# Transformer block with FFNs, bidirectional mLSTM heads, Fourier mixing and context states

A Trainium2 kernel in Tile, and a series of changes to it. Each change is traced through the code, then its result is given.

The kernel runs one block over 1024 sequence tokens and 256 context tokens: feed-forward layers, four mLSTM heads, a Fourier mixing path and a merge. `wunit` streams weights in and splits each into a rounded F32R part and a remainder, and `mm3` sums three TensorE products in PSUM, from where ScalarE and VectorE evacuate and activate. Every buffer is a tile of a tag with a fixed number of slots, listed in `SLOTS` for the main SBUF tags, with four `mm` and two `aux` slots in PSUM; the scheduler orders the engines by the tiles they share. Secondary work is written as generators in `self.bg`, which `tick` advances from inside the matmul loops and `drain` finishes. The order in which tiles of one tag are first written is therefore set by this interleaving.

## The inputs

The reference program's inputs, by name, type and shape:

~~~text
x: float32 [1, 1024, 1024]
c: float32 [1, 1024]
ctx: float32 [1, 256, 1024]
c_ctx: float32 [1024]
w_ada: float32 [1, 1024, 9216]
b_ada: float32 [1, 9216]
norm_g: float32 [1, 6, 1024]
w13_a: float32 [1, 1024, 5632]
w2_a: float32 [1, 2816, 1024]
w_in: float32 [1, 1024, 6672]
b_in: float32 [1, 6672]
conv_w: float32 [1, 3, 2048]
conv_b: float32 [1, 2048]
head_g: float32 [1, 1024]
w_four: float32 [1, 512, 1024]
w_mproj: float32 [1, 1024, 1024]
w_out: float32 [1, 1024, 1024]
w13_b: float32 [1, 1024, 5632]
w2_b: float32 [1, 2816, 1024]
~~~

## The kernel

This version passes the check below. Parts that the changes do not touch are left out, as marked.

~~~python
import math
from collections import deque
from contextlib import ExitStack
import numpy as np
import concourse.bass as bass
import concourse.tile as tile
from concourse import mybir
F32 = mybir.dt.float32
F32R = mybir.dt.float32r
AF = mybir.ActivationFunctionType
ALU = mybir.AluOpType
P = 128
D = 1024
ND = D // P
SEQ = 1024
CTX = 256
TB = 512
NB = SEQ // TB
FF = 2816
NF = FF // P
HEADS = 4
DH = 256
NCH = SEQ // P
NCC = CTX // P
EPS = 1e-6
C_Q, C_K, C_V, C_O, C_G, C_BR = 512, 1536, 2560, 3584, 4608, 4624
SLOT = 514
NEG = -1.0e30
class Kernel:
    def __init__(self, tc, es, a, out):
        self.tc, self.nc, self.a, self.out = tc, tc.nc, a, out
        pool = lambda name, **kw: es.enter_context(tc.tile_pool(name=name, bufs=1, **kw))
        self.sb = pool("sb")
        self.ps = pool("ps", space=bass.MemoryType.PSUM)
        self.dr = pool("dr", space=bass.MemoryType.DRAM)
        self.n = 0
        self.bg = deque()
        self.ahead = deque()
        self.rate = 1.0
        self.credit = 0.0
    def tick(self, part):
        self.credit = min(self.credit + self.rate * part, 8.0)
        while self.bg and self.credit >= 1.0:
            try:
                next(self.bg[0])
                self.credit -= 1.0
            except StopIteration:
                self.bg.popleft()
    def drain(self):
        while self.bg:
            for _ in self.bg.popleft():
                pass
    def later(self, *gens, rate=1.0):
        self.bg.extend(gens)
        self.rate = rate
    def name(self, s):
        self.n += 1
        return f"{s}_{self.n}"
    def const(self, shape, name, dt=F32):
        return self.sb.tile(shape, dt, tag=name, name=name)
    SLOTS = {"u": 16, "g": 36, "st": 4, "m": 4, "o": 8, "t": 3, "b": 2, "rb": 2, "acc": 1, "ld": 2, "wa": 2}
    def slot(self, tag, dt=F32, shape=None):
        t = self.sb.tile([P, SLOT], dt, tag=tag, bufs=self.SLOTS[tag], name=self.name(tag))
        return t if shape is None else t[:, :shape]
    def s512(self, tag, dt=F32):
        return self.slot(tag, dt)[:, :TB]
    def mm(self):
        return self.ps.tile([P, TB], F32, tag="mm", bufs=4, name=self.name("mm"))
    def aux(self, tag="aux"):
        return self.ps.tile([P, TB], F32, tag=tag, bufs=2, name=self.name(tag))
    def gslot(self, f):
        return self.s512("g" if f < 18 else "st" if f < 20 else "m", F32R)
    def scratch(self, shape, name):
        return self.dr.tile(shape, F32, tag=name, name=name)
    def small(self, shape, name, bufs=2, dt=F32):
        return self.sb.tile(shape, dt, tag=name, bufs=bufs, name=self.name(name))
    def wload(self, srcs):
        raw = self.sb.tile([P, 1024], F32, tag="wr", bufs=3, name=self.name("wr"))
        a = srcs[0].shape[1]
        o = 0
        for x in srcs:
            b = x.shape[2]
            self.nc.sync.dma_start(raw[:, : a * sum(y.shape[2] for y in srcs)].rearrange(
                "p (a b) -> p a b", a=a)[:, :, o : o + b], x)
            o += b
        return raw
    def wunit(self, src):
        nc = self.nc
        srcs = src if isinstance(src, list) else [src]
        a = srcs[0].shape[1]
        bs = [x.shape[2] for x in srcs]
        raw = self.ahead.popleft() if self.ahead else self.wload(srcs)
        hi = self.sb.tile([P, 1024], F32R, tag="wh", bufs=3, name=self.name("wh"))
        lo = self.sb.tile([P, 1024], F32R, tag="wl", bufs=3, name=self.name("wl"))
        rv, hv, lv = (t[:, : a * sum(bs)].rearrange("p (a b) -> p a b", a=a) for t in (raw, hi, lo))
        nc.scalar.copy(hv, rv)
        nc.vector.tensor_tensor(lv, rv, hv.bitcast(F32), op=ALU.subtract)
        return hv, lv
    def split_act(self, hi, lo, src):
        self.nc.scalar.copy(hi, src)
        self.nc.vector.tensor_tensor(lo, src, hi.bitcast(F32), op=ALU.subtract)
    def mm3(self, out, st, mv, first, last):
        sh, sl = st
        mh, ml = mv
        mul = self.nc.tensor.matmul
        mul(out, sh, mh, start=first, stop=False)
        mul(out, sh, ml, start=False, stop=False)
        mul(out, sl, mh, start=False, stop=last)
    def setup(self):
# ... lines 110 to 121 left out
        nc.gpsimd.memset(self.mhalf, -0.5)
        def rows(parts, n, name, eng):
            t = self.s512("ld")
            r0 = 0
# ... lines 126 to 214 left out
    def ada_cols(self, row, streams, ch, hf):
        nc = self.nc
        pc = self.aux()
        for d in range(4):
            nc.tensor.transpose(pc[:, 2 * d : 2 * d + 2], row[:2, d * P : (d + 1) * P], self.ident[:2, :2])
        j = slice(ch * 8 + hf * 4, ch * 8 + hf * 4 + 4)
        pv = pc[:, :8].rearrange("p (d s) -> p d s", s=2)
        for s in streams:
            nc.vector.tensor_tensor(self.ada[s][:, j], pv[:, :, s], self.b_ada[:, j], op=ALU.add)
    def pre(self, s, i, halves=(0, 1)):
        nc = self.nc
        key = ("pre", s, i)
        if key not in self.sgl:
            self.sgl[key] = self.const([P, ND], f"pre{s}{i}")
        t = self.sgl[key]
        ada, g = self.ada[s], self.norm_g
        o, n = 4 * halves[0], 4 * len(halves)
        nc.vector.scalar_tensor_tensor(
            t[:, o : o + n], ada[:, (3 * i + 1) * 8 + o : (3 * i + 1) * 8 + o + n], 1.0,
            g[:, 2 * i * 8 + o : 2 * i * 8 + o + n], op0=ALU.add, op1=ALU.mult)
        return t, ada[:, 3 * i * 8 : 3 * i * 8 + 8]
    def post(self, s, i):
        nc = self.nc
        t = self.const([P, ND], f"post{s}{i}")
        nc.vector.scalar_tensor_tensor(
            t, self.ada[s][:, (3 * i + 2) * 8 : (3 * i + 3) * 8], 1.0 if i == 1 else 0.5,
            self.norm_g[:, (2 * i + 1) * 8 : (2 * i + 2) * 8], op0=ALU.mult, op1=ALU.mult)
        return t
    def rstd_of(self, ssq, n, width, name=None):
        nc = self.nc
        t = self.small([P, 16], "rs_t", bufs=4)
        nc.vector.tensor_scalar(t[:, :n], ssq, 1.0 / width, EPS, op0=ALU.mult, op1=ALU.add)
        r = self.const([P, n], name) if name else self.small([P, 16], "rs_r", bufs=4)[:, :n]
        nc.gpsimd.tensor_tensor(r, t[:, :n], self.mhalf[:, :n], op=ALU.pow)
        return r
    def rows_bcast(self, rstd, n):
        pt = self.aux()
        for j in range(n):
            self.nc.tensor.matmul(pt[:, j * P : (j + 1) * P], rstd[:, j : j + 1].to_broadcast([P, P]), self.ident,
                                  start=True, stop=True)
        return pt[:, : n * P]
    def sumsq(self, tiles, T, out, name=None):
        nc = self.nc
        acc = self.slot("acc")[:, :T]
        for d in range(ND):
            if d == 0:
                nc.scalar.activation(acc, tiles[d], AF.Square)
            else:
                sq = self.slot("b")[:, :T]
                nc.scalar.activation(sq, tiles[d], AF.Square)
                nc.vector.tensor_tensor(acc, acc, sq, op=ALU.add)
            yield
        n = T // P
        pt = self.aux()
        for j in range(n):
            nc.tensor.matmul(pt[:, j : j + 1], acc[:, j * P : (j + 1) * P], self.ones, start=True, stop=True)
        out.append(self.rstd_of(pt[:, :n], n, D, name))
    def load_x(self, src, T, name, out, keep=False):
        nc = self.nc
        n = T // P
        xT = self.scratch([D, T], f"xT_{name}")
        ssq = self.small([P, 16], "x_ssq")
        tiles = [self.slot("o")[:, :T] for _ in range(ND)] if keep else []
        for j0 in range(0, n, 2):
            xs = {}
            for j in range(2):
                for hf in range(2):
                    x = xs[j, hf] = self.s512("g" if keep else "o")
                    r = (j0 + j) * P
                    nc.sync.dma_start(x, src[r : r + P, hf * TB : (hf + 1) * TB])
                    junk = self.s512("b")
                    q = 2 * (j0 + j) + hf
                    nc.scalar.activation(junk, x, AF.Square, accum_out=ssq[:, q : q + 1])
                yield
            for d0 in range(0, ND, 2):
                pt = self.aux("qc" if d0 % 4 else "aux")
                for i in range(2):
                    for j in range(2):
                        o = i * 256 + j * P
                        c = ((d0 + i) % 4) * P
                        nc.tensor.transpose(pt[:, o : o + P], xs[j, d0 // 4][:, c : c + P], self.ident)
                pv = pt.rearrange("p (i t) -> p i t", i=2)
                tok = slice(j0 * P, (j0 + 2) * P)
                if keep:
                    for i in range(2):
                        nc.scalar.copy(tiles[d0 + i][:, tok], pv[:, i, :])
                else:
                    o = self.s512("o")
                    nc.scalar.copy(o, pt)
                    nc.gpsimd.dma_start(xT[d0 * P : (d0 + 2) * P, tok].rearrange("(i p) t -> p i t", p=P),
                                        o.rearrange("p (i t) -> p i t", i=2))
                yield
        tot = self.small([P, 16], "x_tot")
        sv = ssq[:, : 2 * n].rearrange("p (j h) -> p j h", h=2)
        nc.vector.tensor_tensor(tot[:, :n], sv[:, :, 0], sv[:, :, 1], op=ALU.add)
        out += [xT, self.rstd_of(tot[:, :n], n, D, f"rx_{name}"), tiles]
    def spill(self, scr, tiles):
        for d, t in enumerate(tiles):
            self.nc.sync.dma_start(scr[d * P : (d + 1) * P, :], t)
            yield
    def prenorm(self, tiles, rstd, T, s, i, u, stages=None):
        nc = self.nc
        hi, lo = u
# ... lines 318 to 333 left out
    def reload(self, scr, T, c0=0):
        def f(d):
            t = self.slot("ld")[:, :T]
            self.nc.gpsimd.dma_start(t, scr[d * P : (d + 1) * P, c0 : c0 + T])
            return t
        return f
    def new_u(self, tag="u"):
        hs = [self.s512(tag, F32R) for _ in range(ND)]
        ls = [self.s512(tag, F32R) for _ in range(ND)]
        return hs, ls
    def ffn_in(self, w13, uh, ul):
# ... lines 345 to 347 left out
        for f in range(NF):
            ab = []
            for col in (f * P, FF + f * P):
                ww = self.wunit(w[:, :, col : col + P])
                pt = self.mm()
                for k in range(ND):
                    self.tick(1 / 8)
                    self.mm3(pt, (ww[0][:, k, :], ww[1][:, k, :]), (uh[k], ul[k]), k == 0, k == ND - 1)
                ab.append(pt)
            sil = self.s512("t")
            nc.scalar.activation(sil, ab[0], AF.Silu)
            nc.vector.tensor_tensor(sil, ab[1], sil, op=ALU.mult)
            gh, gl = self.gslot(f), self.gslot(f)
            self.split_act(gh, gl, sil)
            g.append((gh, gl))
        return g
    def proj_out(self, w2, g):
# ... lines 365 to 367 left out
        for dp in range(ND // 2):
# ... lines 369 to 377 left out
            for j in range(2):
                o = self.s512("o")
                self.nc.scalar.copy(o, pd[j])
                res.append(o)
        return res
    def gain(self, s, i):
        if ("post", s, i) not in self.sgl:
            self.sgl["post", s, i] = self.post(s, i)
        return self.sgl["post", s, i]
    def residual(self, o, T, s, i, base, scr=None, c0=0, r=None, name=None):
        nc = self.nc
        q = []
        yield from self.sumsq(o, T, q)
        sg = self.gain(s, i)
        pt = self.rows_bcast(q[0], T // P)
        rb = self.slot("rb")[:, :T]
        nc.scalar.copy(rb, pt)
        for d in range(ND):
            b = base(d)
            yield
            nc.vector.tensor_tensor(o[d], o[d], rb, op=ALU.mult)
            nc.vector.scalar_tensor_tensor(o[d], o[d], sg[:, d : d + 1], b, op0=ALU.mult, op1=ALU.add)
            if scr is not None:
                nc.gpsimd.dma_start(scr[d * P : (d + 1) * P, c0 : c0 + T], o[d])
        if r is not None:
            yield from self.sumsq(o, T, r, name)
    def ffn_ctx_in(self, w13, uh, ul):
        nc = self.nc
        w = w13.rearrange("(k p) c -> p k c", p=P)
        g = []
        for c in range(6):
            wid = 512 if c < 5 else 256
            if c < 5:
                halves = [[self.mm(), self.mm()], [self.mm(), self.mm()]]
            else:
                halves = [[self.mm(), self.mm()]]
            for k0 in range(0, ND, 2):
                cols = [h * FF + c * 512 for h in range(2)]
                wk = w[:, k0 : k0 + 2, :]
                if c < 5:
                    units = [wk[:, :, o : o + 512] for o in cols]
                else:
                    units = [[wk[:, :, o : o + 256] for o in cols]]
                for h, src in enumerate(units):
                    ww = self.wunit(src)
                    for kk in range(2):
                        k = k0 + kk
                        self.tick(1 / 2)
                        for tt in range(2):
                            s = slice(tt * P, (tt + 1) * P)
                            self.mm3(halves[h][tt], (uh[k][:, s], ul[k][:, s]), (ww[0][:, kk, :], ww[1][:, kk, :]),
                                     k == 0, k == ND - 1)
            gt = []
            for tt in range(2):
                pa = halves[0][tt][:, :wid]
                pb = halves[1][tt][:, :wid] if c < 5 else halves[0][tt][:, 256:512]
                sil = self.s512("t")
                nc.scalar.activation(sil[:, :wid], pa, AF.Silu)
                nc.vector.tensor_tensor(sil[:, :wid], pb, sil[:, :wid], op=ALU.mult)
                gt.append(sil)
            for f2 in range(wid // 256):
                pt = self.aux()
                for i in range(2):
                    for tt in range(2):
                        o = i * 256 + tt * P
                        s = (2 * f2 + i) * P
                        nc.tensor.transpose(pt[:, o : o + P], gt[tt][:, s : s + P], self.ident)
                tag = "uuuuggssmmw"[len(g) // 2]
                tag = {"u": "u", "g": "g", "s": "st", "m": "m", "w": "wa"}[tag]
                gh, gl = self.s512(tag, F32R), self.s512(tag, F32R)
                self.split_act(gh, gl, pt)
                for i in range(2):
                    g.append((gh[:, i * 256 : (i + 1) * 256], gl[:, i * 256 : (i + 1) * 256]))
        return g
    def ffn_ctx_out(self, w2, g):
        nc = self.nc
        w = w2.rearrange("(k p) c -> p k c", p=P)
        pd = [[self.mm(), self.mm()], [self.mm(), self.mm()]]
        for k in range(NF):
            wh, wl = self.wunit(w[:, k : k + 1, :])
            self.tick(1)
            for tt in range(2):
                s = slice(tt * P, (tt + 1) * P)
                for h in range(2):
                    c = slice(h * TB, (h + 1) * TB)
                    self.mm3(pd[tt][h], (g[k][0][:, s], g[k][1][:, s]), (wh[:, 0, c], wl[:, 0, c]),
                             k == 0, k == NF - 1)
        ssq = self.small([P, 16], "x_ssq")
        os = []
        for tt in range(2):
            for h in range(2):
                o = self.s512("o")
                nc.vector.tensor_copy(o, pd[tt][h])
                junk = self.s512("b")
                nc.scalar.activation(junk, o, AF.Square, accum_out=ssq[:, 2 * tt + h : 2 * tt + h + 1])
                os.append(o)
        return os, ssq
    def ctx_residual(self, os, ssq, base, scr, r):
        nc = self.nc
        tot = self.small([P, 16], "x_tot")
        sv = ssq[:, :4].rearrange("p (j h) -> p j h", h=2)
        nc.vector.tensor_tensor(tot[:, :2], sv[:, :, 0], sv[:, :, 1], op=ALU.add)
        rstd = self.rstd_of(tot[:, :2], 2, D)
        for tt in range(2):
            for h in range(2):
                nc.vector.tensor_scalar_mul(os[2 * tt + h], os[2 * tt + h], rstd[:, tt : tt + 1])
            yield
        sg = self.gain(1, 0)
        res = []
        for d in range(ND):
            pt = self.aux()
            for tt in range(2):
                c = (d % 4) * P
                nc.tensor.transpose(pt[:, tt * P : (tt + 1) * P], os[2 * tt + d // 4][:, c : c + P], self.ident)
            b = base(d)
            yield
            o = self.slot("o")[:, :CTX]
            nc.vector.scalar_tensor_tensor(o, pt[:, :CTX], sg[:, d : d + 1], b, op0=ALU.mult, op1=ALU.add)
            nc.gpsimd.dma_start(scr[d * P : (d + 1) * P, :], o)
            res.append(o)
        yield from self.sumsq(res, CTX, r, "rc1")
    def conv(self, xs, T, ct, out):
        nc = self.nc
        w = lambda i: self.cv[:, i, ct : ct + 1]
        t = self.slot("t")[:, :T]
        nc.vector.tensor_scalar(t, xs[:, 1 : T + 1], w(1), w(3), op0=ALU.mult, op1=ALU.add)
        nc.vector.scalar_tensor_tensor(t, xs[:, 0:T], w(0), t, op0=ALU.mult, op1=ALU.add)
        nc.vector.scalar_tensor_tensor(t, xs[:, 2 : T + 2], w(2), t, op0=ALU.mult, op1=ALU.add)
        th = self.slot("t")[:, :T]
        nc.scalar.activation(th, t, AF.Tanh, scale=1.0 if ct < 8 else 16.0)
        nc.vector.scalar_tensor_tensor(out, th, 1.0, t, op0=ALU.add, op1=ALU.mult)
    def tok_major(self, wcol, stat, ntt, sinks):
        w = self.a["w_in"][0].rearrange("(k p) c -> p k c", p=P)
        ps = [self.mm() for _ in range(ntt)]
        for k0 in range(0, ND, 2):
            ww = self.wunit(w[:, k0 : k0 + 2, wcol : wcol + 512])
            for kk in range(2):
                k = k0 + kk
                self.tick(1 / 2)
                for tt in range(ntt):
                    self.mm3(ps[tt], stat(k, tt), (ww[0][:, kk, :], ww[1][:, kk, :]), k == 0, k == ND - 1)
        for tt in range(ntt):
            sinks(tt, ps[tt])
    def bias_row(self, col, tag="rb"):
        t = self.s512(tag)
        self.nc.gpsimd.dma_start(t, self.a["b_in"][0][col : col + 512].unsqueeze(0).to_broadcast([P, 512]))
        return t
    def v_sink(self, v, nchunk, base, brow):
        nc = self.nc
        def sink(tt, pt):
            c = base + tt
            for i in range(2):
                t = v[i][c // 2][:, (c % 2) * 257 : (c % 2) * 257 + 257]
                nc.vector.tensor_tensor(t[:, :256], pt[:, i * 256 : (i + 1) * 256], brow[:, i * 256 : (i + 1) * 256],
                                        op=ALU.add)
                nc.gpsimd.memset(t[:, 256:257], 1.0)
        return sink
    def gate_weights(self):
        nc = self.nc
        raw = self.sb.tile([P, 1024], F32, tag="wr", bufs=3, name=self.name("wr"))
        hi = self.sb.tile([P, 1024], F32R, tag="wh", bufs=3, name=self.name("wh"))
        lo = self.sb.tile([P, 1024], F32R, tag="wl", bufs=3, name=self.name("wl"))
# ... lines 540 to 549 left out
    def gate_rows(self, psums, T, m0, full, nm):
        nc = self.nc
        R = 36
        n = T // P
        NC = n * len(psums)
# ... lines 555 to 619 left out
        for hb, (b, r, cm, e) in enumerate(halves):
# ... lines 621 to 627 left out
            if full:
                M = cm
# ... lines 630 to 635 left out
                qs += [e, b, M]
            for q, t in enumerate(qs):
                pt = self.aux()
                for j in range(n):
                    nc.tensor.transpose(pt[:, j * R : (j + 1) * R], t[:, j * P : (j + 1) * P], self.ident[:R, :R])
                pv = pt[:, : n * R].rearrange("p (c r) -> p c r", r=R)
                for i, c in enumerate((0, 32)):
                    nc.vector.tensor_copy(cols[:, q, hb * n : (hb + 1) * n, i * 4 : i * 4 + 4], pv[:, :, c : c + 4])
        return cols, rs, db, mo
    def state_keys(self, ktok, wk):
        kw = self.small([P, DH], "kw")
        self.nc.scalar.activation(kw, ktok, AF.Copy, scale=wk)
        return kw
    def state_step(self, kw, vaug, dec, C, new):
        nc = self.nc
        for i in range(2):
            pt = self.aux()
            nc.tensor.matmul(pt[:, :257], kw[:, i * P : (i + 1) * P], vaug, start=True, stop=True)
            s = slice(i * 257, (i + 1) * 257)
            if C is None:
                nc.vector.tensor_copy(new[:, s], pt[:, :257])
            else:
                nc.vector.scalar_tensor_tensor(new[:, s], C[:, s], dec, pt[:, :257], op0=ALU.mult, op1=ALU.add)
    def ctx_project(self, u):
        nc = self.nc
        uh, ul = u
        stat = lambda k, tt: (uh[k][:, tt * P : (tt + 1) * P], ul[k][:, tt * P : (tt + 1) * P])
        gw = self.gate_weights()
        pg = self.mm()
        for k in range(ND):
            self.mm3(pg[:100, :CTX], (gw[0][:, k, :], gw[1][:, k, :]), (uh[k], ul[k]), k == 0, k == ND - 1)
        gates = self.gate_rows([pg], CTX, None, False, "c")
        kt = [self.slot("u") for _ in range(HEADS)]
        va = [self.slot("o") for _ in range(HEADS)]
        for c in range(2):
            raw = [None, None]
            def sink(tt, pt):
                raw[tt] = self.s512("u")
                nc.scalar.copy(raw[tt], pt)
            self.tok_major(C_K + c * 512, stat, 2, sink)
            for f in range(4):
                ct = 4 * c + f
                pt = self.aux()
                for tt in range(2):
                    nc.tensor.transpose(pt[:, tt * P : (tt + 1) * P], raw[tt][:, f * P : (f + 1) * P], self.ident)
                xs = self.slot("wa")
                nc.gpsimd.memset(xs[:, 0:1], 0.0)
                nc.gpsimd.memset(xs[:, CTX + 1 : CTX + 2], 0.0)
                nc.scalar.activation(xs[:, 1 : CTX + 1], pt[:, :CTX], AF.Identity, bias=self.prm[:, 80 + ct : 81 + ct])
                kf = self.slot("ld")[:, :CTX]
                self.conv(xs, CTX, 8 + ct, kf)
                pt = self.aux()
                for tt in range(2):
                    nc.tensor.transpose(pt[:, tt * P : (tt + 1) * P], kf[:, tt * P : (tt + 1) * P], self.ident)
                h, i = ct // 2, ct % 2
                dst = kt[h][:, :512].rearrange("p (c d) -> p c d", c=2)[:, :, i * P : (i + 1) * P]
                nc.vector.tensor_copy(dst, pt[:, :256].rearrange("p (c d) -> p c d", c=2))
        for c in range(2):
            br = self.bias_row(C_V + c * 512)
            self.tok_major(C_V + c * 512, stat, 2, self.v_sink([[va[2 * c]], [va[2 * c + 1]]], 2, 0, br))
        cols, rs, db, mo = gates
        self.cst = self.scratch([HEADS * 2, P, SLOT], "cst")
        for h in range(HEADS):
            for d in range(2):
                C = None
                i = d * 4 + h
                for c in ((0, 1), (1, 0))[d]:
                    N = C if C is not None else self.slot("st")
                    kw = self.state_keys(kt[h][:, c * 256 : (c + 1) * 256], cols[:, 0, c, i : i + 1])
                    self.state_step(kw, va[h][:, c * 257 : (c + 1) * 257], db[:, i, c : c + 1], C, N)
                    C = N
                nc.gpsimd.dma_start(self.cst[h * 2 + d], C)
        self.m0 = mo
    def feat_major(self, col, u2, sink):
        w = self.a["w_in"][0].rearrange("(k p) c -> p k c", p=P)
        ww = self.wunit(w[:, :, col : col + P])
        ps = [self.mm() for _ in range(NB)]
        for b in range(NB):
            for k in range(ND):
                self.tick(1 / 16)
                self.mm3(ps[b], (ww[0][:, k, :], ww[1][:, k, :]), (u2[b][0][k], u2[b][1][k]), k == 0, k == ND - 1)
        sink(ps)
    def gate_proj(self, col, pc, scr, r, u2):
        nc = self.nc
        def sink(ps):
            for b in range(NB):
                t = self.s512("b")
                nc.scalar.activation(t, ps[b], AF.Tanh, bias=self.hp[:, pc : pc + 1], scale=0.5)
                nc.gpsimd.dma_start(scr[r * P : (r + 1) * P, b * TB : (b + 1) * TB], t)
        self.feat_major(col, u2, sink)
    def qk_proj(self, ct, u2):
        nc = self.nc
        outs = [self.s512("u") for _ in range(NB)]
        def sink(ps):
            xs = [self.slot("wa") for _ in range(NB)]
            bias = self.prm[:, 72 + ct : 73 + ct]
            ev = lambda o, i: nc.scalar.activation(o, i, AF.Identity, bias=bias)
            nc.gpsimd.memset(xs[0][:, 0:1], 0.0)
            nc.gpsimd.memset(xs[1][:, TB + 1 : TB + 2], 0.0)
            ev(xs[0][:, 1 : TB + 1], ps[0])
            ev(xs[1][:, 1 : TB + 1], ps[1])
            nc.vector.tensor_copy(xs[1][:, 0:1], xs[0][:, TB : TB + 1])
            nc.vector.tensor_copy(xs[0][:, TB + 1 : TB + 2], xs[1][:, 1:2])
            for b in range(NB):
                self.conv(xs[b], TB, ct, outs[b])
        self.feat_major(C_Q + ct * P, u2, sink)
        return outs
    def mlstm_head(self, h, q, k, v, gates):
# ... lines 744 to 756 left out
        def tokens(c):
            if ktok[c // 2] is None:
                ktok[c // 2] = self.slot("g")
            pt = self.aux()
            for i in range(2):
                nc.tensor.transpose(pt[:, i * P : (i + 1) * P], at(k, i, c), self.ident)
            nc.scalar.copy(kt(c), pt[:, :256])
# ... lines 764 to 779 left out
        def weights(c):
            A, B = self.s512("m"), self.s512("m")
            W = A[:, :256].rearrange("p (d s) -> p d s", d=2)
            SW = A[:, 256:512].rearrange("p (d s) -> p d s", d=2)
# ... lines 784 to 789 left out
            S = self.aux()
# ... lines 791 to 818 left out
            work[c] = A, B, den
        def turn(c):
            A, B, den = work[c]
            pt = self.aux()
            nc.tensor.transpose(pt[:, :P], B[:, :P], self.ident)
            nc.scalar.copy(B[:, P : 2 * P], pt[:, :P])
        def values(c):
            A, B, den = work[c]
            hh = B[:, 256:512]
            pv = self.aux()
            nc.tensor.matmul(pv[:, :DH], B[:, P : 2 * P], va(c)[:, :DH], start=True, stop=True)
            nc.vector.tensor_tensor(hh, pv[:, :DH], hh, op=ALU.add)
            nc.scalar.activation(A[:, :DH], hh, AF.Square, accum_out=den[:, 10:11])
            rstd = self.rstd_of(den[:, 10:11], 1, DH)
            nc.vector.tensor_scalar_mul(hh, hh, rstd)
        def store(c):
            A, B, den = work.pop(c)
            hh = B[:, 256:512]
            pt = self.aux()
            for i in range(2):
                nc.tensor.transpose(pt[:, i * P : (i + 1) * P], hh[:, i * P : (i + 1) * P], self.ident)
            hT = B[:, :256].rearrange("p (i t) -> p i t", i=2)
            for i in range(2):
                j = 64 + 2 * h + i
                nc.scalar.activation(hT[:, i, :], pt[:, i * P : (i + 1) * P], AF.Copy, scale=self.hp[:, j : j + 1])
            dst = self.hn[h * DH : (h + 1) * DH, c * P : (c + 1) * P].rearrange("(i p) t -> p i t", p=P)
            nc.gpsimd.dma_start(dst, hT)
        while q[1] is None:
            yield
        kw[0] = self.state_keys(kt(0), col(0, 0, 0))
        for c in range(NCH + 1):
            if c < NCH:
                weights(c)
                yield
                turn(c)
            if c > 0:
                store(c - 1)
            yield
            if c < NCH:
                values(c)
                if c + 1 < NCH - 1:
                    kw[c + 1] = self.state_keys(kt(c + 1), col(0, c + 1, 0))
                yield
    def fourier_cols(self, u2):
        nc = self.nc
        kc = self.s512("m")
        nc.sync.dma_start(kc[:, :256], self.a["dft64"])
        self.z1 = [self.scratch([SEQ, 512], f"z1_{i}") for i in range(2)]
        br = self.bias_row(0, "st")
        for b in range(NB):
            def sink(tt, pt):
                z = self.s512("t")
                nc.vector.tensor_tensor(z, pt, br, op=ALU.add)
                for i in range(2):
                    po = self.aux()
                    nc.tensor.matmul(po, kc[:, i * P : (i + 1) * P], z, start=True, stop=True)
                    o = self.s512("t")
                    nc.scalar.copy(o, po)
                    r0 = b * TB + tt * P
                    nc.gpsimd.dma_start(self.z1[i][r0 : r0 + P, :], o)
            self.tok_major(0, lambda k, tt: (u2[b][0][k][:, tt * P : (tt + 1) * P], u2[b][1][k][:, tt * P : (tt + 1) * P]),
                           4, sink)
    def fourier_rest(self):
        nc = self.nc
        kr, kh = self.s512("rb"), self.s512("rb")
        nc.sync.dma_start(kr, self.a["dft16"])
        nc.sync.dma_start(kh[:, :256], self.a["dft128"])
        self.yf = self.scratch([4, P, 8, P], "yf")
        for j in range(8):
            zz = []
            for i in range(2):
                t = self.s512("ld")
                nc.sync.dma_start(t, self.z1[i].rearrange("(r c) h -> r c h", c=64)[:, j * 8 : (j + 1) * 8, :])
                zz.append(t)
            Y = [self.s512("acc"), self.s512("b")]
            for g2 in range(2):
                pt = self.mm()
                for gg in range(2):
                    g = 2 * g2 + gg
                    for i in range(2):
                        nc.tensor.matmul(pt[:, gg * 256 : (gg + 1) * 256], zz[i][:, g * P : (g + 1) * P],
                                         kr[:, i * 256 : (i + 1) * 256], start=i == 0, stop=i == 1)
                pv = pt.rearrange("p (g i t) -> p g i t", g=2, i=2)
                for i in range(2):
                    dst = Y[i].rearrange("p (g t) -> p g t", g=4)[:, 2 * g2 : 2 * g2 + 2, :]
                    (nc.scalar.copy if i else nc.vector.tensor_copy)(dst, pv[:, :, i, :])
            pt = self.mm()
            for i in range(2):
                nc.tensor.matmul(pt, kh[:, i * P : (i + 1) * P], Y[i], start=i == 0, stop=i == 1)
            o = self.s512("b")
            nc.scalar.copy(o, pt)
            nc.gpsimd.dma_start(self.yf[:, :, j, :].rearrange("g p t -> p g t"), o.rearrange("p (g t) -> p g t", g=4))
# ... lines 911 to 961 left out
    def store_out(self, hs, b):
        nc = self.nc
        for j in range(TB // P):
            for hf in range(2):
                pt = self.aux()
                for i in range(4):
                    nc.tensor.transpose(pt[:, i * P : (i + 1) * P], hs[hf * 4 + i][:, j * P : (j + 1) * P], self.ident)
                o = self.s512("t")
                (nc.scalar.copy if hf else nc.vector.tensor_copy)(o, pt)
                r = b * TB + j * P
                nc.gpsimd.dma_start(self.out[0, r : r + P, hf * TB : (hf + 1) * TB], o)
                yield
    def to_tokens(self, scr, b, dst):
        nc = self.nc
        for d in range(ND):
# ... lines 977 to 1028 left out
    def run(self):
# ... lines 1030 to 1064 left out
        def enter(b):
            u2.append(self.new_u("g"))
            yield from self.prenorm(self.reload(self.h1, TB, b * TB), r1[b], TB, 0, 1, u2[b])
        self.later(enter(0), enter(1), rate=1.0)
        g = self.ffn_ctx_in(w13, *uc)
        os, ssq = self.ffn_ctx_out(w2, g)
        self.drain()
        self.later(self.ctx_residual(os, ssq, self.reload(xc[0], CTX), self.h1c, rc1), rate=2.0)
        gw = self.gate_weights()
        pg = [self.mm() for _ in range(NB)]
        for b in range(NB):
# ... lines 1076 to 1080 left out
            pg[b] = t
        uc = ctx_u([self.slot("u", F32R) for _ in range(ND)])
        self.later(self.prenorm(self.reload(self.h1c, CTX), rc1, CTX, 1, 1, uc), rate=2.0)
        self.fourier_cols(u2)
        self.drain()
        self.ctx_project(uc)
        gates = self.gate_rows(pg, TB, self.m0, True, "l")
        self.hn = self.scratch([D, SEQ], "hn")
        self.th_o, self.th_f, self.th_m = (self.scratch([D, SEQ], f"th_{i}") for i in "ofm")
        fill = [(col, pc, scr, r) for col, pc, scr in ((C_O, 88, self.th_o), (C_BR, 96, self.th_f),
                                                       (C_BR + D, 104, self.th_m)) for r in range(ND)]
        v = None
        for h in range(HEADS):
            if h % 2 == 0:
                v = [[self.slot("u") for _ in range(4)] for _ in range(2)]
                br = self.bias_row(C_V + h * DH)
                for b in range(NB):
                    self.tok_major(C_V + h * DH,
                                   lambda k, tt: (u2[b][0][k][:, tt * P : (tt + 1) * P],
                                                  u2[b][1][k][:, tt * P : (tt + 1) * P]),
                                   4, self.v_sink(v, NCH, b * 4, br))
            k = [self.qk_proj(8 + 2 * h + i, u2) for i in range(2)]
            q = [None, None]
            self.later(self.mlstm_head(h, q, k, v[h % 2], gates), rate=5.0)
            for i in range(2):
                q[i] = self.qk_proj(2 * h + i, u2)
            self.rate = 5.0
            if h == 0:
                self.fourier_rest()
            for col, pc, scr, r in fill[h * 6 : h * 6 + 6]:
                self.gate_proj(col + r * P, pc + r, scr, r, u2)
            self.drain()
        self.h2 = self.scratch([D, SEQ], "h2")
        r2 = [[], []]
        nxt = None
        for b in range(NB):
            o = self.merge(b)
            self.drain()
            self.later(self.residual(o, TB, 0, 1, self.reload(self.h1, TB, b * TB), self.h2, b * TB, r2[b], f"r2_{b}"),
                       rate=2.0)
            if b == 0:
                nxt = self.new_u()
                self.later(self.prenorm(self.reload(self.h2, TB), r2[0], TB, 0, 2, nxt), rate=2.0)
        w13, w2 = a["w13_b"][0], a["w2_b"][0]
        for b in range(NB):
            g = self.ffn_in(w13, *nxt)
            self.drain()
            if b == 1:
                self.final(w2, g, h2t, b)
                break
            nxt = self.new_u()
            self.later(self.prenorm(self.reload(self.h2, TB, TB), r2[1], TB, 0, 2, nxt), rate=0.5)
            o = self.proj_out(w2, g)
            self.drain()
            h2t = self.scratch([TB, D], "h2t")
            self.later(self.residual(o, TB, 0, 2, self.reload(self.h2, TB)), self.store_out(o, b),
                       self.to_tokens(self.h2, 1, h2t), rate=1.0)
_INS = ["x", "c", "ctx", "c_ctx", "w_ada", "b_ada", "norm_g", "w13_a", "w2_a", "w_in", "b_in", "conv_w", "conv_b",
        "head_g", "w_four", "w_mproj", "w_out", "w13_b", "w2_b"]
def constants():
    def cs(n):
        i = np.arange(n)
        ph = 2.0 * np.pi * ((i[:, None] * i[None, :]) % n) / n
        return np.cos(ph), np.sin(ph)
# ... lines 1145 to 1157 left out
def emit(tc, a, out):
    with ExitStack() as es:
        k = Kernel(tc, es, a, out)
        k.run()
        return k
def kernel(**inputs):
# ... lines 1164 to 1169 left out
    for n, x in host.items():
        arrays[f"in_{n}_dram"] = x
        a[n] = nc.dram_tensor(f"in_{n}_dram", x.shape, mybir.dt.from_np(x.dtype), kind="ExternalInput").ap()
    out = nc.dram_tensor("out_0_dram", (1, SEQ, D), F32, kind="ExternalOutput").ap()
# ... lines 1174 to 1178 left out
~~~

## The check

Each version is built for the chip and then run in the instruction-level simulator with its race detector on. The run must end, and the outputs must be finite and agree with the reference within bounds. A version can fail by a data race (a PSUM bank conflict among them), a semaphore race, a deadlock, NaN or inf, wrong values, a read of memory that it has not written, or a refusal by the build. The simulator fills memory that was never written with NaN and refuses most reads of bytes that still belong to an earlier tile. Tile gives a tile its slot at its first write; tiles of one tag take their slots in the order in which the code first writes them, while other ready work may be reordered; a deadlock over slots is found when the kernel is built.

## Change 1, to the kernel above

This one passes the check and is taken as given; a later change starts from it.

~~~diff
--- before.py
+++ after.py
@@ -482,6 +482,7 @@
             for h in range(2):
                 nc.vector.tensor_scalar_mul(os[2 * tt + h], os[2 * tt + h], rstd[:, tt : tt + 1])
             yield
+        yield
         sg = self.gain(1, 0)
         res = []
         for d in range(ND):
@@ -667,9 +668,30 @@
         gates = self.gate_rows([pg], CTX, None, False, "c")
         kt = [self.slot("u") for _ in range(HEADS)]
         va = [self.slot("o") for _ in range(HEADS)]
+        self.cst = self.scratch([HEADS * 2, P, SLOT], "cst")
+        self.m0 = gates[3]
+        def key_in(f, c, raw):
+            ct = 4 * c + f
+            pt = self.aux()
+            for tt in range(2):
+                nc.tensor.transpose(pt[:, tt * P : (tt + 1) * P], raw[tt][:, f * P : (f + 1) * P], self.ident)
+            xs = self.slot("wa")
+            nc.gpsimd.memset(xs[:, 0:1], 0.0)
+            nc.gpsimd.memset(xs[:, CTX + 1 : CTX + 2], 0.0)
+            nc.scalar.activation(xs[:, 1 : CTX + 1], pt[:, :CTX], AF.Identity, bias=self.prm[:, 80 + ct : 81 + ct])
+            kf = self.slot("ld")[:, :CTX]
+            self.conv(xs, CTX, 8 + ct, kf)
+            self.defer(lambda: key_out(ct, kf), 2.0)
+        def key_out(ct, kf):
+            pt = self.aux()
+            for tt in range(2):
+                nc.tensor.transpose(pt[:, tt * P : (tt + 1) * P], kf[:, tt * P : (tt + 1) * P], self.ident)
+            h, i = ct // 2, ct % 2
+            dst = kt[h][:, :512].rearrange("p (c d) -> p c d", c=2)[:, :, i * P : (i + 1) * P]
+            nc.vector.tensor_copy(dst, pt[:, :256].rearrange("p (c d) -> p c d", c=2))
         for c in range(2):
             raw = [None, None]
-            def sink(tt, pt):
+            def sink(tt, pt, raw=raw):
                 raw[tt] = self.s512("u")
                 nc.scalar.copy(raw[tt], pt)
             self.tok_major(C_K + c * 512, stat, 2, sink)
~~~

## Change 2, on top of change 1

~~~diff
--- before.py
+++ after.py
@@ -36,9 +36,19 @@
         self.n = 0
         self.bg = deque()
         self.ahead = deque()
+        self.deferred = deque()
         self.rate = 1.0
         self.credit = 0.0
+    def defer(self, fn, parts=1.0):
+        self.deferred.append([parts, fn])
+    def flush(self):
+        while self.deferred:
+            self.deferred.popleft()[1]()
     def tick(self, part):
+        for d in self.deferred:
+            d[0] -= part
+        while self.deferred and self.deferred[0][0] <= 0:
+            self.deferred.popleft()[1]()
         self.credit = min(self.credit + self.rate * part, 8.0)
         while self.bg and self.credit >= 1.0:
             try:
@@ -47,9 +57,11 @@
             except StopIteration:
                 self.bg.popleft()
     def drain(self):
+        self.flush()
         while self.bg:
             for _ in self.bg.popleft():
                 pass
+            self.flush()
     def later(self, *gens, rate=1.0):
         self.bg.extend(gens)
         self.rate = rate
@@ -269,6 +281,7 @@
         for j in range(n):
             nc.tensor.matmul(pt[:, j : j + 1], acc[:, j * P : (j + 1) * P], self.ones, start=True, stop=True)
         out.append(self.rstd_of(pt[:, :n], n, D, name))
+        yield
     def load_x(self, src, T, name, out, keep=False):
         nc = self.nc
         n = T // P
@@ -388,6 +401,8 @@
         nc = self.nc
         q = []
         yield from self.sumsq(o, T, q)
+        yield
+        yield
         sg = self.gain(s, i)
         pt = self.rows_bcast(q[0], T // P)
         rb = self.slot("rb")[:, :T]
@@ -435,20 +450,22 @@
                 nc.scalar.activation(sil[:, :wid], pa, AF.Silu)
                 nc.vector.tensor_tensor(sil[:, :wid], pb, sil[:, :wid], op=ALU.mult)
                 gt.append(sil)
-            for f2 in range(wid // 256):
-                pt = self.aux()
-                for i in range(2):
-                    for tt in range(2):
-                        o = i * 256 + tt * P
-                        s = (2 * f2 + i) * P
-                        nc.tensor.transpose(pt[:, o : o + P], gt[tt][:, s : s + P], self.ident)
-                tag = "uuuuggssmmw"[len(g) // 2]
-                tag = {"u": "u", "g": "g", "s": "st", "m": "m", "w": "wa"}[tag]
-                gh, gl = self.s512(tag, F32R), self.s512(tag, F32R)
-                self.split_act(gh, gl, pt)
-                for i in range(2):
-                    g.append((gh[:, i * 256 : (i + 1) * 256], gl[:, i * 256 : (i + 1) * 256]))
+            self.defer(lambda gt=gt, n=wid // 256: self.ctx_turn(gt, n, g))
         return g
+    def ctx_turn(self, gt, n, g):
+        nc = self.nc
+        for f2 in range(n):
+            pt = self.aux()
+            for i in range(2):
+                for tt in range(2):
+                    o = i * 256 + tt * P
+                    s = (2 * f2 + i) * P
+                    nc.tensor.transpose(pt[:, o : o + P], gt[tt][:, s : s + P], self.ident)
+            tag = {"u": "u", "g": "g", "s": "st", "m": "m", "w": "wa"}["uuuuggssmmw"[len(g) // 2]]
+            gh, gl = self.s512(tag, F32R), self.s512(tag, F32R)
+            self.split_act(gh, gl, pt)
+            for i in range(2):
+                g.append((gh[:, i * 256 : (i + 1) * 256], gl[:, i * 256 : (i + 1) * 256]))
     def ffn_ctx_out(self, w2, g):
         nc = self.nc
         w = w2.rearrange("(k p) c -> p k c", p=P)
@@ -696,22 +713,7 @@
                 nc.scalar.copy(raw[tt], pt)
             self.tok_major(C_K + c * 512, stat, 2, sink)
             for f in range(4):
-                ct = 4 * c + f
-                pt = self.aux()
-                for tt in range(2):
-                    nc.tensor.transpose(pt[:, tt * P : (tt + 1) * P], raw[tt][:, f * P : (f + 1) * P], self.ident)
-                xs = self.slot("wa")
-                nc.gpsimd.memset(xs[:, 0:1], 0.0)
-                nc.gpsimd.memset(xs[:, CTX + 1 : CTX + 2], 0.0)
-                nc.scalar.activation(xs[:, 1 : CTX + 1], pt[:, :CTX], AF.Identity, bias=self.prm[:, 80 + ct : 81 + ct])
-                kf = self.slot("ld")[:, :CTX]
-                self.conv(xs, CTX, 8 + ct, kf)
-                pt = self.aux()
-                for tt in range(2):
-                    nc.tensor.transpose(pt[:, tt * P : (tt + 1) * P], kf[:, tt * P : (tt + 1) * P], self.ident)
-                h, i = ct // 2, ct % 2
-                dst = kt[h][:, :512].rearrange("p (c d) -> p c d", c=2)[:, :, i * P : (i + 1) * P]
-                nc.vector.tensor_copy(dst, pt[:, :256].rearrange("p (c d) -> p c d", c=2))
+                self.defer(lambda f=f, c=c, raw=raw: key_in(f, c, raw), 0.5 + f)
         for c in range(2):
             br = self.bias_row(C_V + c * 512)
             self.tok_major(C_V + c * 512, stat, 2, self.v_sink([[va[2 * c]], [va[2 * c + 1]]], 2, 0, br))
@@ -889,14 +891,15 @@
         br = self.bias_row(0, "st")
         for b in range(NB):
             def sink(tt, pt):
-                z = self.s512("t")
+                z = self.s512("g")
                 nc.vector.tensor_tensor(z, pt, br, op=ALU.add)
+                self.defer(lambda z=z, r0=b * TB + tt * P: turn(z, r0), 0.5 + 0.5 * tt)
+            def turn(z, r0):
                 for i in range(2):
                     po = self.aux()
                     nc.tensor.matmul(po, kc[:, i * P : (i + 1) * P], z, start=True, stop=True)
                     o = self.s512("t")
                     nc.scalar.copy(o, po)
-                    r0 = b * TB + tt * P
                     nc.gpsimd.dma_start(self.z1[i][r0 : r0 + P, :], o)
             self.tok_major(0, lambda k, tt: (u2[b][0][k][:, tt * P : (tt + 1) * P], u2[b][1][k][:, tt * P : (tt + 1) * P]),
                            4, sink)
~~~

The change adds a queue of deferred work run by `tick` and `drain`, and postpones the context FFN transposes, the key convolutions and the `fourier_cols` matmuls through it. Two things are to be checked: whether the two `ld` slots suffice when `key_out` calls queue behind `key_in` calls, and whether `ctx_turn` has filled `g` and `key_out` has filled `kt` before each is read.

`tok_major` makes eight ticks of 1/2, and the four `key_in` calls of `c = 0` carry 0.5, 1.5, 2.5 and 3.5. In the next projection they run at ticks 1, 3, 5 and 7, each appending its `key_out` behind the remaining `key_in` calls, so the first `key_out` follows the fourth `key_in`. The third `kf` waits for one of two `ld` slots, and the fourth `conv` behind it for a `t` slot. The first `key_out` needs neither: it reads the finished first `kf` and takes an `aux` slot that the copy into `xs` has emptied. It goes ahead as ready work, frees an `ld` slot, and the third `kf` follows.

For `c = 1` the last `key_out` comes at tick 3 of the second value projection, before the state loop reads `kt`. The last `ctx_turn` carries 1.0, and `self.tick(1)` at `k = 0` runs it ahead of `g[k]`, completing 5·4 + 2 = 22 entries, which is `NF`. `u2` leaves four of 36 `g` slots for four `z`.

Verdict: it passes the check.

Result: the version passed the check.

## Change 3, on top of change 2

~~~diff
--- before.py
+++ after.py
@@ -717,19 +717,28 @@
         for c in range(2):
             br = self.bias_row(C_V + c * 512)
             self.tok_major(C_V + c * 512, stat, 2, self.v_sink([[va[2 * c]], [va[2 * c + 1]]], 2, 0, br))
+        self.cst = self.scratch([HEADS * 2, P, SLOT], "cst")
+        self.m0 = gates[3]
+        self.later(self.ctx_states(kt, va, gates), rate=3.0)
+    def ctx_states(self, kt, va, gates):
+        nc = self.nc
         cols, rs, db, mo = gates
-        self.cst = self.scratch([HEADS * 2, P, SLOT], "cst")
-        for h in range(HEADS):
-            for d in range(2):
-                C = None
-                i = d * 4 + h
-                for c in ((0, 1), (1, 0))[d]:
-                    N = C if C is not None else self.slot("st")
-                    kw = self.state_keys(kt[h][:, c * 256 : (c + 1) * 256], cols[:, 0, c, i : i + 1])
-                    self.state_step(kw, va[h][:, c * 257 : (c + 1) * 257], db[:, i, c : c + 1], C, N)
-                    C = N
+        todo = [(h, d, c) for h in range(HEADS) for d in range(2) for c in ((0, 1), (1, 0))[d]]
+        keys = lambda h, d, c: self.state_keys(kt[h][:, c * 256 : (c + 1) * 256],
+                                               cols[:, 0, c, d * 4 + h : d * 4 + h + 1])
+        kw = deque([keys(*todo[0])])
+        C = None
+        for n, (h, d, c) in enumerate(todo):
+            i = d * 4 + h
+            if n + 1 < len(todo):
+                kw.append(keys(*todo[n + 1]))
+            N = self.slot("st") if n % 2 == 0 else C
+            self.state_step(kw.popleft(), va[h][:, c * 257 : (c + 1) * 257], db[:, i, c : c + 1],
+                            C if n % 2 else None, N)
+            C = N
+            if n % 2:
                 nc.gpsimd.dma_start(self.cst[h * 2 + d], C)
-        self.m0 = mo
+            yield
     def feat_major(self, col, u2, sink):
         w = self.a["w_in"][0].rearrange("(k p) c -> p k c", p=P)
         ww = self.wunit(w[:, :, col : col + P])
@@ -891,7 +900,7 @@
         br = self.bias_row(0, "st")
         for b in range(NB):
             def sink(tt, pt):
-                z = self.s512("g")
+                z = self.s512("t")
                 nc.vector.tensor_tensor(z, pt, br, op=ALU.add)
                 self.defer(lambda z=z, r0=b * TB + tt * P: turn(z, r0), 0.5 + 0.5 * tt)
             def turn(z, r0):
~~~

The change turns the context state updates into a generator `ctx_states` left queued when `ctx_project` returns, and moves the deferred `z` tiles of `fourier_cols` from tag `g` to tag `t`. Two things are to be checked: whether `kt`, `va`, `cols` and `db` stay valid until `ctx_states` reads them, and whether three `t` slots can serve four waiting `z` tiles and the `o` tiles of `turn`.

`ctx_states` has 16 steps and runs in the ticks of the first head's value projection. `self.credit` reached its cap of 8 while `self.bg` was empty in `ctx_project`, and it gains 1.5 per tick, so step 16 is emitted at tick 7 of 8, before `v_sink` writes a `u` tile. A tile keeps its slot until all its accessors are done, so `kt`, `va`, `cols` and `db` hold their values when read.

`fourier_cols` is emitted earlier. Its `b = 0` sinks write four `z` tiles, z0 to z3, into the three `t` slots, and the turns follow in the `b = 1` projection. z3 waits until the first `turn` has read z0 with both matmuls; these fill both `aux` slots, and z3 takes the slot of z0. The first `o` is next in `t`, where z1, z2 and z3 now hold all three slots. Freeing z1 takes the matmuls of the second `turn`, which need `aux`. Freeing `aux` takes `nc.scalar.copy(o, po)`, which needs that `o`. Three of three `t` and two of two `aux` wait on each other, and nothing can move.

Verdict: it deadlocks.

Result: the version deadlocked.

~~~text
DeadlockException: Deadlock detected!
Tile gr0_1788_8718 (needed by I-8724, InstMemset from kernel.py::577) is waiting for a slot of tag 'gr0' of pool 'sb' (bufs=1); all of that tag's slots are held by gr0_1658_8168.
Tile gr1_1789_8719 (needed by I-8725, InstMemset from kernel.py::577) is waiting for a slot of tag 'gr1' of pool 'sb' (bufs=1); all of that tag's slots are held by gr1_1659_8169.
Tile gr2_1790_8720 (needed by I-8726, InstMemset from kernel.py::577) is waiting for a slot of tag 'gr2' of pool 'sb' (bufs=1); all of that tag's slots are held by gr2_1660_8170.
Tile gr3_1791_8721 (needed by I-8727, InstMemset from kernel.py::577) is waiting for a slot of tag 'gr3' of pool 'sb' (bufs=1); all of that tag's slots are held by gr3_1661_8171.
[cut]
~~~

## Change 4, on top of change 2

~~~diff
--- before.py
+++ after.py
@@ -717,19 +717,29 @@
         for c in range(2):
             br = self.bias_row(C_V + c * 512)
             self.tok_major(C_V + c * 512, stat, 2, self.v_sink([[va[2 * c]], [va[2 * c + 1]]], 2, 0, br))
+            if c == 0:
+                self.flush()
+            self.later(self.ctx_states((2 * c, 2 * c + 1), kt, va, gates), rate=3.0)
+        self.drain()
+    def ctx_states(self, heads, kt, va, gates):
+        nc = self.nc
         cols, rs, db, mo = gates
-        self.cst = self.scratch([HEADS * 2, P, SLOT], "cst")
-        for h in range(HEADS):
-            for d in range(2):
-                C = None
-                i = d * 4 + h
-                for c in ((0, 1), (1, 0))[d]:
-                    N = C if C is not None else self.slot("st")
-                    kw = self.state_keys(kt[h][:, c * 256 : (c + 1) * 256], cols[:, 0, c, i : i + 1])
-                    self.state_step(kw, va[h][:, c * 257 : (c + 1) * 257], db[:, i, c : c + 1], C, N)
-                    C = N
+        todo = [(h, d, c) for h in heads for d in range(2) for c in ((0, 1), (1, 0))[d]]
+        keys = lambda h, d, c: self.state_keys(kt[h][:, c * 256 : (c + 1) * 256],
+                                               cols[:, 0, c, d * 4 + h : d * 4 + h + 1])
+        kw = deque([keys(*todo[0])])
+        C = None
+        for n, (h, d, c) in enumerate(todo):
+            i = d * 4 + h
+            if n + 1 < len(todo):
+                kw.append(keys(*todo[n + 1]))
+            N = self.slot("st") if n % 2 == 0 else C
+            self.state_step(kw.popleft(), va[h][:, c * 257 : (c + 1) * 257], db[:, i, c : c + 1],
+                            C if n % 2 else None, N)
+            C = N
+            if n % 2:
                 nc.gpsimd.dma_start(self.cst[h * 2 + d], C)
-        self.m0 = mo
+            yield
     def feat_major(self, col, u2, sink):
         w = self.a["w_in"][0].rearrange("(k p) c -> p k c", p=P)
         ww = self.wunit(w[:, :, col : col + P])
@@ -891,15 +901,14 @@
         br = self.bias_row(0, "st")
         for b in range(NB):
             def sink(tt, pt):
-                z = self.s512("g")
+                z = self.s512("t")
                 nc.vector.tensor_tensor(z, pt, br, op=ALU.add)
-                self.defer(lambda z=z, r0=b * TB + tt * P: turn(z, r0), 0.5 + 0.5 * tt)
-            def turn(z, r0):
                 for i in range(2):
                     po = self.aux()
                     nc.tensor.matmul(po, kc[:, i * P : (i + 1) * P], z, start=True, stop=True)
                     o = self.s512("t")
                     nc.scalar.copy(o, po)
+                    r0 = b * TB + tt * P
                     nc.gpsimd.dma_start(self.z1[i][r0 : r0 + P, :], o)
             self.tok_major(0, lambda k, tt: (u2[b][0][k][:, tt * P : (tt + 1) * P], u2[b][1][k][:, tt * P : (tt + 1) * P]),
                            4, sink)
~~~

The change runs the context state updates as generators `ctx_states` drained at the end of `ctx_project`, and returns the `fourier_cols` matmuls to `sink`, undeferred, with `z` in tag `t`. Two things are to be checked: whether the three `t` slots suffice for each `z` and its two `o` tiles, and whether all `key_out` writes to `kt` are emitted before `ctx_states` reads them.

`sink` writes one `z`, then twice fills a `po` in `aux`, copies it to an `o` and sends that out with `nc.gpsimd.dma_start`. One `z` and two `o` make three `t` tiles for three slots. The next `z` can take the slot of the old one, whose last reader is the second matmul; the next `o` can take a slot whose `dma_start` is already emitted. Each `po` is emptied by the copy that follows its matmul. Every release thus stands before the tile that needs it, and neither `t` nor `aux` closes a circle.

A projection ticks 8 × 1/2 parts, and each `key_in` adds a `key_out` of 2.0. When the first value projection ends, six of eight `key_out` calls have run, and two remain with 0.5 and 1.5. `self.flush()` emits them, and only then is the first `ctx_states` queued, for heads 0 and 1, whose `va` tiles that projection filled. Heads 2 and 3 follow the second projection and finish in `self.drain()`. All `kt` writes precede the reads.

Verdict: it passes the check.

Result: the version passed the check.
